# A change to a kernel

A Trainium2 kernel in raw Bass. Each change is traced through the code before it is run; then its result is given, and at the end why.

## The inputs

From the reference program:

~~~python
D_MODEL = 1024
BATCH = 1
SEQ = 256
DEPTH = 2
HEAD_DIM = 64
MLA_HEADS = 8
MLA_Q_RANK = 192
MLA_KV_RANK = 128
MLA_NOPE = 64
MLA_ROPE = 32
MLA_V = 64
ROPE_THETA = 10000.0
FOX_HEADS = 8
DSA_HEADS = 8
IDX_HEADS = 8
IDX_DIM = 32
DSA_MAX_TOPK = 256
N_BRANCH = 3
BRANCH_WIDTH = MLA_HEADS * MLA_V
D_FF = 2816
CONV_WIDTH = 3
Q_BLOCK = 128
LN_EPS = 1e-5
RMS_EPS = 1e-6
DEEPNORM_ALPHA = (2 * DEPTH) ** 0.25
DEEPNORM_BETA = (8 * DEPTH) ** -0.25
SPLIT_SIZES = (
    MLA_Q_RANK, MLA_KV_RANK, MLA_ROPE,
    FOX_HEADS * HEAD_DIM, FOX_HEADS * HEAD_DIM, FOX_HEADS * HEAD_DIM, FOX_HEADS,
    DSA_HEADS * HEAD_DIM, HEAD_DIM, HEAD_DIM,
    IDX_HEADS * IDX_DIM, IDX_DIM, IDX_HEADS,
    N_BRANCH * D_MODEL,
)
D_IN = sum(SPLIT_SIZES)
kernel_name = 'hybrid_mla_fox_dsa_deepnorm'
_drawn_inputs = setup_inputs
def setup_inputs(seed: int = 0) -> dict:
    key = jax.random.key(seed)
    ks = jax.random.split(key, 20)
    f32 = jnp.float32
    nrm = lambda k, shape, scale: jax.random.normal(k, shape, f32) * scale
    x = nrm(ks[0], (BATCH, SEQ, D_MODEL), 1.0)
    start = jax.random.randint(ks[1], (BATCH, 1), 0, 1024, dtype=jnp.int32)
    positions = start + jnp.arange(SEQ, dtype=jnp.int32)[None, :]
    w_in = nrm(ks[2], (DEPTH, D_MODEL, D_IN), D_MODEL ** -0.5)
    b_gate = nrm(ks[3], (DEPTH, N_BRANCH, D_MODEL), 0.02)
    b_forget = 1.0 + 3.0 * jax.random.uniform(ks[4], (DEPTH, FOX_HEADS), f32)
    mla_q_norm = 1.0 + nrm(ks[5], (DEPTH, MLA_Q_RANK), 0.02)
    mla_kv_norm = 1.0 + nrm(ks[6], (DEPTH, MLA_KV_RANK), 0.02)
    mla_w_uq = nrm(ks[7], (DEPTH, MLA_Q_RANK, MLA_HEADS * (MLA_NOPE + MLA_ROPE)), MLA_Q_RANK ** -0.5)
    mla_w_ukv = nrm(ks[8], (DEPTH, MLA_KV_RANK, MLA_HEADS * (MLA_NOPE + MLA_V)), MLA_KV_RANK ** -0.5)
    w_branch = nrm(ks[9], (DEPTH, N_BRANCH, BRANCH_WIDTH, D_MODEL), DEEPNORM_BETA * BRANCH_WIDTH ** -0.5)
    w_out = nrm(ks[10], (DEPTH, D_MODEL, D_MODEL), DEEPNORM_BETA * D_MODEL ** -0.5)
    ln1_g = 1.0 + nrm(ks[11], (DEPTH, D_MODEL), 0.02)
    ln1_b = nrm(ks[12], (DEPTH, D_MODEL), 0.02)
    ffn_w_up = nrm(ks[13], (DEPTH, D_MODEL, 2 * D_FF), D_MODEL ** -0.5)
    ffn_conv_w = nrm(ks[14], (DEPTH, CONV_WIDTH, D_FF), CONV_WIDTH ** -0.5)
    ffn_conv_b = nrm(ks[15], (DEPTH, D_FF), 0.02)
    ffn_w_down = nrm(ks[16], (DEPTH, D_FF, D_MODEL), DEEPNORM_BETA * D_FF ** -0.5)
    ln2_g = 1.0 + nrm(ks[17], (DEPTH, D_MODEL), 0.02)
    ln2_b = nrm(ks[18], (DEPTH, D_MODEL), 0.02)
    return {'x': x, 'positions': positions, 'w_in': w_in, 'b_gate': b_gate, 'b_forget': b_forget,
            'mla_q_norm': mla_q_norm, 'mla_kv_norm': mla_kv_norm, 'mla_w_uq': mla_w_uq, 'mla_w_ukv': mla_w_ukv,
            'w_branch': w_branch, 'w_out': w_out, 'ln1_g': ln1_g, 'ln1_b': ln1_b,
            'ffn_w_up': ffn_w_up, 'ffn_conv_w': ffn_conv_w, 'ffn_conv_b': ffn_conv_b, 'ffn_w_down': ffn_w_down,
            'ln2_g': ln2_g, 'ln2_b': ln2_b}
def setup_inputs(seed=0):
    import zlib
    import numpy as np
    out = dict(_drawn_inputs(seed))
    spreads = {}
    factors = {'b_gate': 8.0, 'mla_q_norm': 8.0, 'mla_kv_norm': 8.0, 'ffn_conv_b': 8.0}
    for name, (base, spread) in spreads.items():
        noise = np.random.default_rng([zlib.crc32(name.encode()), seed]).standard_normal(out[name].shape)
        drawn = base * np.exp(spread * noise) if base else spread * noise
        out[name] = __import__('jax').numpy.asarray(drawn.astype(out[name].dtype))
    for name, factor in factors.items():
        out[name] = (out[name] * factor).astype(out[name].dtype)
    return out
~~~

## The kernel

This version passes the check below. Parts that the changes do not touch are left out, as marked.

~~~python
from contextlib import ExitStack
import numpy as np
import concourse.bass as bass
from concourse import mybir
F32 = mybir.dt.float32
F32R = mybir.dt.float32r
BF16 = mybir.dt.bfloat16
I32 = mybir.dt.int32
ACT = mybir.ActivationFunctionType
ALU = mybir.AluOpType
AX = mybir.AxisListType
P = 128
T = 256
NT = T // P
DM = 1024
KD = DM // P
H = 8
NB = 3
HD = 64
ROPE = 32
# ... lines 21 to 38 left out
ZW = Z_IW + IH
PANEL = 2048
A_AT, FV_AT, FQ_AT, UQ_AT, FK_AT, KEYS_AT, IQ_AT, UKV_AT, SQ_AT = 0, 2, 4, 6, 7, 9, 10, 11, 12
GATE_AT = 14
BR_AT = GATE_AT + NB * KD // 2
OUT_AT = BR_AT + 2 * NB
UP_AT = OUT_AT + 4
DOWN_AT = UP_AT + FT
DOWN_K = [4, 3, 3, 3, 3, 3, 3]
NP = DOWN_AT + 2 * len(DOWN_K)
NGATED = 4
PADS = (48, 24, 112, 48, 208)
NHI, NLO = 4, 6
EARLY = (A_AT, A_AT + 1)
FIRST_SHIFT = 32
SKEWED = 4
UP_BY_TOKEN = 3
MASKED = 1e30
LOWEST = -3.0e38
TAKEN = -3.3e38
SLOTS = NB * H
PAIRS = SLOTS // 2
FOX, MLA, DSA = 0, 1, 2
W_BRANCH = (1, 0, 2)
# ... lines 63 to 68 stand in the diff
B_NOPE, B_ROPE = (0, 1), 2
B_VALUES = (2, 3)
B_TURNED_Q, B_TURNED_K = 5, 4
B_CUM = 4
B_INDEX = (0, 1, 2, 3)
B_PROJ = (4, 5, 7)
B_R = ((2, 3), (0, 1))
B_X = ((4, 5), (6, 7))
B_VEC = (4, 3)
B_UP = (6, 7, 4, 5)
B_UP_TOK = (2, 0, 4)
FEATURES = ((FQ_AT, 2), (FQ_AT + 1, 2), (FK_AT, 2), (FK_AT + 1, 2), (KEYS_AT, 1), (IQ_AT, 2), (SQ_AT, 2), (SQ_AT + 1, 2))
FEATURE_NO = {p: sum(n for q, n in FEATURES if q < p) for p, _ in FEATURES}
FEATURE_TILES = sum(n for _, n in FEATURES)
BY_DVE = {FK_AT, FK_AT + 1, KEYS_AT}
PER = dict(
    weights_hi=NP, weights_lo=NP, panel_used=NP, first_hi=3, first_lo=3, third_hi=1, third_lo=1,
    x_ready_0=4, x_ready_1=4, x_turned=4 * NT, x_hi_ready=4 * NT, x_lo_ready=4 * NT,
# ... lines 87 to 94 left out
    index_product=NT, index_relu_ready=NT, index_masked=NT, selection_ready=1,
    gate_product=SLOTS // 2, gate_ready=SLOTS, query_rope_turned=1, key_rope_turned=1, query_rope_ready=1, key_rope_ready=1, key_ropes_ready=1,
# ... lines 97 to 101 left out
    residual_product=4, variances_ready=2 * NT, deviations_ready=2 * NT, up_tokens_product=UP_BY_TOKEN, up_tokens_ready=NT * UP_BY_TOKEN, up_turned=UP_BY_TOKEN,
    conv_first_tap=FT, conv_ready=FT, gelu_ready=FT, hidden_ready=FT, hidden_hi_ready=FT, hidden_lo_ready=FT,
)
def build_program(nc, x, positions, w_in, b_gate, b_forget, q_norm, kv_norm, w_uq, w_ukv, w_branch, w_out,
                  ln1_g, ln1_b, w_up, conv_w, conv_b, w_down, ln2_g, ln2_b, out):
    ctx = ExitStack()
    with ctx:
# ... lines 109 to 114 left out
        s_panel_used = sem("panel_used")
# ... lines 116 to 123 left out
        s_x_lo_ready = sem("x_lo_ready")
# ... lines 125 to 157 left out
        s_index_relu_ready = sem("index_relu_ready")
        s_index_masked = sem("index_masked")
        s_selection_ready = sem("selection_ready")
        s_gate_product = sem("gate_product")
        s_gate_ready = sem("gate_ready")
# ... lines 163 to 186 left out
        s_up_tokens_ready = sem("up_tokens_ready")
# ... lines 188 to 194 left out
        loaded = [ctx.enter_context(nc.semaphore(f"w_loaded{i}")) for i in range(NLO + len(EARLY))]
# ... lines 196 to 206 left out
        def at(name, l, count):
            return l * PER[name] + count
# ... lines 209 to 218 left out
        def slot_of(l, p, n):
            return n + p - A_AT if is_early(l, p) else turn_of(l, p) % n
# ... lines 221 to 227 left out
        ps = ctx.enter_context(nc.psum_tensor("ps", [P, 8, 512], F32))
        with ExitStack() as over:
            raw = over.enter_context(nc.sbuf_tensor("raw", [P, NLO, PANEL], F32))
        w_lo = sb("w_lo", [P, NLO, PANEL], F32R)
        w_hi = sb("w_hi", [P, NHI, PANEL], F32R)
        x_tok = sb("x_tok", [P, NT, DM])
        sb("beside_x", [P, PADS[0]])
        xt_hi = sb("xt_hi", [P, KD, T], F32R)
        xt_lo = sb("xt_lo", [P, KD, T], F32R)
# ... lines 237 to 262 left out
        with ExitStack() as att:
# ... lines 264 to 321 left out
            with ExitStack() as heads:
                sh = sized(heads)
                prob = sh("prob", [P, 2, 2, 3 * P])
# ... lines 325 to 329 left out
        with ExitStack() as ffn:
# ... lines 331 to 337 left out
            u_tok = sf("u_tok", [P, NT, UP_BY_TOKEN, 2 * P])
# ... lines 339 to 360 left out
        SPAN = (slice(0, P), slice(P, 3 * P))
# ... lines 362 to 369 left out
        def panel_raw(l, p):
            if is_early(l, p):
                return early_raw[:, p - A_AT, :]
            return raw[:, slot_of(l, p, NLO), FIRST_SHIFT if p in EARLY else 0:]
        def panel_lo(l, p):
            if is_early(l, p):
                return early_lo[:, p - A_AT, :]
            return w_lo[:, slot_of(l, p, NLO), FIRST_SHIFT if p in EARLY else 0:]
        def panel_hi(l, p):
            if is_early(l, p):
                return early_hi[:, p - A_AT, :]
            return w_hi[:, slot_of(l, p, NHI), FIRST_SHIFT if p in EARLY else 0:]
# ... lines 382 to 399 left out
        def even_slot_pair(s, lag):
            i, odd = divmod(s - lag, 2)
            return [i] if not odd and 0 <= i < PAIRS else []
        def fourth_slot_pairs(s, lag):
            return [i // 2 for i in even_slot_pair(s, lag) if i % 2]
        def spread_rows(w, a):
            return w[HD * a:HD * a + HD]
        def x_half(t, half):
            k = KD // 2
            return ((slice(None), slice(k * half, k * half + k), slice(P * t, P * t + P)),
                    ps[:, B_X[t][half], :].rearrange("p (k t) -> p k t", t=P))
        def by_head(w, n):
            return w.rearrange("p (h n) -> p h n", n=n)
        def plain_psum(a):
            return ps[HD * a:HD * a + HD, B_NOPE[0]:B_NOPE[1] + 1, :].rearrange("p b (j t) -> p (b j) t", j=2)
        def plain(w, a):
# ... lines 416 to 421 stand in the diff
        def loads(l, p):
            if (l, p) == (0, A_AT + 1):
                return 1
            if p in (A_AT, A_AT + 1):
                return len(TOK_COLS) + (1 if (l, p) != (0, 0) else 0)
            return {KEYS_AT: 3, UQ_AT: 4}.get(p, 2)
        def loaded_count(l, p):
            return 16 * sum(loads(*divmod(g, NP)) for g in range(l * NP + p + 1)
                            if slot_of(*divmod(g, NP), NLO) == slot_of(l, p, NLO))
        def weight_rows(w, l, r0, nr, c0, ncol):
            return w[bass.ds(l, 1), r0:r0 + nr, c0:c0 + ncol].rearrange("a (k p) n -> p (a k) n", p=P)
        def view(flat, k, ncol, k0=0, nk=None):
            nk = k - k0 if nk is None else nk
            return flat[:, 0:k * ncol].rearrange("p (k n) -> p k n", k=k)[:, k0:k0 + nk, :]
        def halves(l, p):
            s = panel_raw(l, p)
# ... lines 438 to 478 left out
            if p < UP_AT:
                kh, c = divmod(p - OUT_AT, 2)
                return cut(w_out, 512 * kh, 4, 512 * c, 512)
            if p < DOWN_AT:
                return up_halves(l, s, p - UP_AT)
# ... lines 484 to 510 left out
        def _(sp):
# ... lines 512 to 515 left out
            (dst, src), values_in = first_panel(0)[:2]
            sp.dma_start(dst[:, 0:1, :], src[:, 0:1, :]).then_inc(s_first_in, 16)
            sp.dma_start(*values_in).then_inc(s_first_in, 16)
            sp.dma_start(dst[:, 1:2, :], src[:, 1:2, :]).then_inc(s_second_in, 16)
            for dst, src in first_panel(1)[:2]:
                sp.dma_start(dst, src).then_inc(loaded[slot_of(0, 0, NLO)], 16)
# ... lines 522 to 527 left out
            sp.dma_start(*more).then_inc(loaded[slot_of(0, 1, NLO)], 16)
            for l in range(DEPTH):
                for p in range(NP):
                    if used_before(l, p, NLO):
                        sp.wait_ge(s_panel_used, used_before(l, p, NLO))
                    for dst, src in halves(l, p) if (l, p) not in ((0, 0), (0, 1)) else []:
                        sp.dma_start(dst, src).then_inc(loaded[slot_of(l, p, NLO)], 16)
# ... lines 535 to 544 left out
        def _(pe):
            def product(dst, a_hi, a_lo, b_hi, b_lo, first, last):
                pe.matmul(dst, a_hi, b_hi, start=first, stop=False)
                pe.matmul(dst, a_hi, b_lo, start=False, stop=False)
                return pe.matmul(dst, a_lo, b_hi, start=False, stop=last)
# ... lines 550 to 552 left out
            def token_half(l, p, t, k_of, nk, ncol, lhs, dst, first, last):
                whi, wlo = view(panel_hi(l, p), nk, ncol), view(panel_lo(l, p), nk, ncol)
                tok = slice(P * t, P * t + P)
                for k in range(nk):
                    ins = product(dst, lhs[0][:, k_of + k, tok], lhs[1][:, k_of + k, tok], whi[:, k, :], wlo[:, k, :],
                                  first and k == 0, last and k == nk - 1)
                return ins
            def by_token(l, p, k_of, nk, ncol, lhs, banks, first, last):
                pe.wait_ge(s_weights_lo, at("weights_lo", l, p + 1))
                for t in range(NT):
                    yield t, token_half(l, p, t, k_of, nk, ncol, lhs, ps[:, banks[t], 0:ncol], first, last)
            def one_token_first(l, panels, lhs, turn):
                for t in range(NT):
                    for n, (p, c, k_of, nk, first, last) in enumerate(panels):
# ... lines 567 to 570 left out
                        elif n == turn:
                            turn_x(*(later(l, p, NP - p) if p >= DOWN_AT else (l, 1)), 0)
                        ins = token_half(l, p, t, k_of, nk, 512, lhs, ps[:, B_R[c][t], :], first, last)
                        if t == 1:
                            ins.then_inc(s_panel_used, 1)
                        elif last:
# ... lines 577 to 580 left out
            def turn_x(l, j, t, parts=range(2)):
                for half in parts:
                    if l == 0 and j == 0:
                        pe.wait_ge(s_x_in[2 * half + t], 16)
                    elif t == 0:
# ... lines 586 to 596 left out
            def first_token_panel():
                whi, wlo = view(panel_hi(0, A_AT), 4, ZW), view(panel_lo(0, A_AT), 4, ZW)
                for t in range(NT):
                    pe.wait_ge(s_x_lo_ready, t + 1)
                    for k in range(4):
# ... lines 602 to 611 left out
                        tok = slice(P * t, P * t + P)
                        ins = product(ps[:, B_TOK[0][t], 0:ZW], xt_hi[:, k, tok], xt_lo[:, k, tok], whi[:, k, :], wlo[:, k, :],
                                      k == 0, False)
                ins.then_inc(s_panel_used, 1)
            def second_token_panel():
                whi, wlo = view(panel_hi(0, A_AT + 1), 4, ZW), view(panel_lo(0, A_AT + 1), 4, ZW)
                for k in range(4):
# ... lines 619 to 622 left out
                    for t in range(NT):
                        if k == 0:
                            pe.wait_ge(s_x_lo_ready, NT + t + 1)
                        tok = slice(P * t, P * t + P)
                        ins = product(ps[:, B_TOK[0][t], 0:ZW], xt_hi[:, 4 + k, tok], xt_lo[:, 4 + k, tok], whi[:, k, :],
                                      wlo[:, k, :], False, k == 3)
                        if k == 3 and t == 0:
                            ins.then_inc(s_tokens_product, 1)
                ins.then_inc(s_panel_used, 1)
            def token_panel(l, chunk, half):
                if chunk == 0:
                    pe.wait_ge(s_x_lo_ready, at("x_lo_ready", l, 4))
                first, ncol = ((A_AT, ZW), (FV_AT, H * HD))[chunk]
                for t, ins in by_token(l, first + half, 4 * half, 4, ncol, (xt_hi, xt_lo), B_TOK[chunk], half == 0, half == 1):
                    if half == 1 and t == 0:
                        ins.then_inc(s_tokens_product, 1)
                ins.then_inc(s_panel_used, 1)
            def token_panel_half(l, t, chunk, half):
                first, ncol = ((A_AT, ZW), (FV_AT, H * HD))[chunk]
                if t == 0:
                    pe.wait_ge(s_weights_lo, at("weights_lo", l, first + half + 1))
                pe.wait_ge(s_x_lo_ready, at("x_lo_ready", l, 2 * t + half + 1))
                ins = token_half(l, first + half, t, 4 * half, 4, ncol, (xt_hi, xt_lo), ps[:, B_TOK[chunk][t], 0:ncol],
                                 half == 0, half == 1)
                if t == 1:
                    ins.then_inc(s_panel_used, 1)
                elif half == 1:
# ... lines 650 to 657 left out
            def feature_panel(l, p):
# ... lines 659 to 661 left out
                whi, wlo = view(panel_hi(l, p), KD, w), view(panel_lo(l, p), KD, w)
                for i in range(n):
# ... lines 664 to 666 left out
                    for k in range(KD):
                        ins = product(feature_psum(p, i), whi[:, k, cols], wlo[:, k, cols], xt_hi[:, k, :], xt_lo[:, k, :],
# ... lines 669 to 671 left out
                    else:
                        ins.then_inc(s_panel_used, 1)
# ... lines 674 to 680 left out
            def mla_queries(l):
                p = UQ_AT
                whi, wlo = panel_hi(l, p), panel_lo(l, p)
# ... lines 684 to 688 left out
                for t in range(NT):
                    tok, dst = slice(P * t, P * t + P), ps[:, B_ROPE, T * t:T * t + T]
                    both = slice(more + H * HD, more + H * QK)
                    product(dst, c_hi[:, 0, tok], c_lo[:, 0, tok], whi[:, rope], wlo[:, rope], True, False)
                    pe.matmul(dst, c_hi[:, 2, tok], whi[:, both], start=False, stop=False)
                    ins = pe.matmul(dst, c_lo[:, 2, tok], whi[:, both], start=False, stop=True)
                ins.then_inc(s_mla_q_product, 1)
                for j in range(4):
                    cols, dst = slice(P * j, P * j + P), ps[:, B_NOPE[j // 2], T * (j % 2):T * (j % 2) + T]
                    both = slice(more + P * j, more + P * j + P)
                    product(dst, whi[:, cols], wlo[:, cols], c_hi[:, 0, :], c_lo[:, 0, :], True, False)
                    pe.matmul(dst, whi[:, both], c_hi[:, 2, :], start=False, stop=False)
                    ins = pe.matmul(dst, whi[:, both], c_lo[:, 2, :], start=False, stop=True)
                ins.then_inc(s_panel_used, 1)
            def mla_keys(l):
                p = UKV_AT
                whi, wlo = panel_hi(l, p), panel_lo(l, p)
                pe.wait_ge(s_mla_q_ready, at("mla_q_ready", l, NT))
                pe.wait_ge(s_weights_lo, at("weights_lo", l, p + 1))
                for t in range(NT):
                    tok = slice(P * t, P * t + P)
                    product(ps[:, B_VALUES[t], :], c_hi[:, 1, tok], c_lo[:, 1, tok], whi[:, 512:1024], wlo[:, 512:1024],
                            True, True).then_inc(s_mla_kv_product, 1)
                for j in range(4):
                    cols = slice(P * j, P * j + P)
                    ins = product(ps[:, B_NOPE[j // 2], T * (j % 2):T * (j % 2) + T], whi[:, cols], wlo[:, cols],
                                  c_hi[:, 1, :], c_lo[:, 1, :], True, True)
                ins.then_inc(s_panel_used, 1)
            def gate_tile(l, s):
# ... lines 718 to 724 left out
                whi, wlo = view(panel_hi(l, p), KD, T), view(panel_lo(l, p), KD, T)
                cols = slice(P * (s % 2), P * (s % 2) + P)
                for k in range(KD):
                    ins = product(ps[:, B_GATE[s % 2], 0:T], whi[:, k, cols], wlo[:, k, cols],
                                  xt_hi[:, k, :], xt_lo[:, k, :], k == 0, k == KD - 1)
                if s % 2:
                    ins.then_inc(s_panel_used, 1)
# ... lines 732 to 739 left out
            def index_logits(l, t):
# ... lines 741 to 746 left out
                else:
                    pe.wait_ge(s_index_relu_ready, at("index_relu_ready", l, 1))
                keys = P * (t + 1)
                for j in range(2):
                    for i in range(4):
                        rows = slice(IDIM * i, IDIM * i + IDIM)
                        ins = pe.matmul(ps[:, B_INDEX[i], keys * j:keys * j + keys], iq_t[rows, j, P * t:P * t + P],
                                        ik_t[rows, 0:keys], start=True, stop=True)
                ins.then_inc(s_index_product, 1)
            def turn_query_rope(l):
                pe.wait_ge(s_queries_rotated, at("queries_rotated", l, 1))
                for g in range(2):
                    for t in range(NT):
                        ins = pe.transpose(ps[:, B_TURNED_Q, T * g + P * t:T * g + P * t + P], q_rope[:, t, P * g:P * g + P], ident[:])
                ins.then_inc(s_query_rope_turned, 1)
            def turn_key_rope(l):
                pe.wait_ge(s_decay_ready, at("decay_ready", l, 1))
                pe.wait_ge(s_rotated, at("rotated", l, 1))
                for t in range(NT):
                    ins = pe.transpose(ps[0:ROPE, B_TURNED_K, P * t:P * t + P], kr[:, t, :], ident[:])
# ... lines 767 to 776 stand in the diff
                for t in range(NT):
                    for a in range(2):
                        if b == MLA:
                            q, k = qm_t[0:QK, 2 * j + a, :], km_t[0:QK, 2 * j + a, :]
                        elif b == FOX:
# ... lines 782 to 788 stand in the diff
                if i > 0:
                    pe.wait_ge(s_turned_even_ready, at("turned_even_ready", l, i))
                    pe.wait_ge(s_turned_odd_ready, at("turned_odd_ready", l, i))
                for a in range(2):
                    pe.wait_ge(s_probs_normed, at("probs_normed", l, 2 * i + a + 1))
                    for c in range(3):
                        ins = pe.transpose(ps[:, B_PT[a], P * c:P * c + P], prob[:, i % 2, a, P * c:P * c + P], ident[:])
                    ins.then_inc(s_probs_turned, 1)
            def values(l, g):
                pe.wait_ge(s_turned_even_ready, at("turned_even_ready", l, 2 * g + 2))
                pe.wait_ge(s_turned_odd_ready, at("turned_odd_ready", l, 2 * g + 2))
                if g > 0:
                    pe.wait_ge(s_outputs_lo_ready, at("outputs_lo_ready", l, g))
                for i in (2 * g, 2 * g + 1):
                    b, j = divmod(i, 4)
                    dst = ps[:, B_O, T * (i % 2):T * (i % 2) + T]
# ... lines 805 to 813 left out
            def branch_panel(l, q, tiles=range(4)):
                n, c = divmod(q, 2)
                whi, wlo = panel(l, BR_AT + q, 4, 512)
                if c == 0 and 0 in tiles:
                    pe.wait_ge(s_outputs_lo_ready, at("outputs_lo_ready", l, 2 * (n + 1)))
                for jj in tiles:
# ... lines 820 to 825 left out
                    for k in range(4):
                        cols = slice(P * jj, P * jj + P)
                        ins = product(dst, whi[:, k, cols], wlo[:, k, cols], *outputs(4 * n + k), k == 0, k == 3)
                    if jj < 3:
                        ins.then_inc(s_proj_product, 1)
                    else:
                        ins.then_inc(s_panel_used, 1)
            def ffn_up(l, f):
                pe.wait_ge(s_weights_lo, at("weights_lo", l, UP_AT + f + 1))
                if f >= len(B_UP):
                    pe.wait_ge(s_hidden_ready, at("hidden_ready", l, f - len(B_UP) + 1))
                whi, wlo = view(panel_hi(l, UP_AT + f), KD, 2 * P), view(panel_lo(l, UP_AT + f), KD, 2 * P)
                for i in range(2):
                    for k in range(KD):
                        cols = slice(P * i, P * i + P)
                        ins = product(ps[:, B_UP[f % len(B_UP)], T * i:T * i + T], whi[:, k, cols], wlo[:, k, cols],
                                      xt_hi[:, k, :], xt_lo[:, k, :], k == 0, k == KD - 1)
                ins.then_inc(s_panel_used, 1)
            def up_by_token(l, t, f, turn):
                if t == 0:
                    pe.wait_ge(s_weights_lo, at("weights_lo", l, UP_AT + f + 1))
                else:
                    pe.wait_ge(s_up_tokens_ready, at("up_tokens_ready", l, f + 1))
                whi, wlo = view(panel_hi(l, UP_AT + f), KD, 2 * P), view(panel_lo(l, UP_AT + f), KD, 2 * P)
                tok = slice(P * t, P * t + P)
                for k in range(KD):
                    if f == 0 and k % 4 == 0:
                        pe.wait_ge(s_x_lo_ready, at("x_lo_ready", l, 4 + 2 * t + k // 4 + 1))
                    if turn and k == KD // 2:
                        turn_x(l, 1, 1, (0,))
                    ins = product(ps[:, B_UP_TOK[f], 0:2 * P], xt_hi[:, k, tok], xt_lo[:, k, tok], whi[:, k, :], wlo[:, k, :],
                                  k == 0, k == KD - 1)
                if t == 0:
                    ins.then_inc(s_up_tokens_product, 1)
                else:
                    ins.then_inc(s_panel_used, 1)
                if turn:
                    turn_x(l, 1, 1, (1,))
            def turn_up(l, f):
                pe.wait_ge(s_up_tokens_ready, at("up_tokens_ready", l, UP_BY_TOKEN + f + 1))
                for i in range(2):
                    for t in range(NT):
                        ins = pe.transpose(ps[:, B_UP[f % len(B_UP)], T * i + P * t:T * i + P * t + P],
                                           u_tok[:, t, f, P * i:P * i + P], ident[:])
                ins.then_inc(s_up_turned, 1)
            pe.wait_ge(s_const, N_CONST)
            for l in range(DEPTH):
                if l == 0:
                    keep_clock_up(B_X[1][1], 8)
                    turn_x(l, 0, 0, (0,))
                    keep_clock_up(B_X[1][1], 20)
                    first_token_panel()
                    second_token_panel()
                    token_panel(l, 1, 0)
                    token_panel(l, 1, 1)
                    turn_vectors(l)
                    pe.wait_ge(s_vectors_ready, at("vectors_ready", l, 1))
# ... lines 883 to 896 left out
                feature_panel(l, FQ_AT + 1)
                mla_queries(l)
                feature_panel(l, FK_AT)
                decay_sums(l)
                turn_query_rope(l)
                feature_panel(l, FK_AT + 1)
                feature_panel(l, KEYS_AT)
                turn_key_rope(l)
                feature_panel(l, IQ_AT)
                mla_keys(l)
                feature_panel(l, SQ_AT)
                index_logits(l, 0)
                feature_panel(l, SQ_AT + 1)
                index_logits(l, 1)
                for s in range(LAST_SLOT + 1):
                    if s < SLOTS:
# ... lines 913 to 920 stand in the diff
                        if s < SLOTS:
                            pe.transpose(ps[:, B_QK, 0:P], ident[:], ident[:])
                        else:
                            pe.wait_ge(s_maxima_ready, at("maxima_ready", l, SLOTS))
                            pe.transpose(ps[:, B_S[0], 0:P], ident[:], ident[:])
                        values(l, g)
                    if SLOTS <= s:
                        branch_panel(l, s - SLOTS, (2, 3))
                for q in range(LAST_SLOT - SLOTS + 1, 2 * NB):
                    branch_panel(l, q)
                one_token_first(l, [(OUT_AT + i, i % 2, 4 * (i // 2), 4, i < 2, i >= 2) for i in range(4)], (mg_hi, mg_lo), 2)
                for f in range(UP_BY_TOKEN):
                    up_by_token(l, 0, f, f == UP_BY_TOKEN - 1)
                for f in range(UP_BY_TOKEN):
                    up_by_token(l, 1, f, False)
                turn_up(l, 0)
                turn_up(l, 1)
                ffn_up(l, 3)
                turn_up(l, 2)
                for f in range(4, FT):
                    ffn_up(l, f)
                ng = len(DOWN_K)
                for c in range(2):
                    for g in range(ng if c == 0 else ng - SKEWED):
                        k0, nk = sum(DOWN_K[:g]), DOWN_K[g]
                        if c == 0:
                            pe.wait_ge(s_hidden_lo_ready, at("hidden_lo_ready", l, k0 + nk))
                        for t, ins in by_token(l, DOWN_AT + ng * c + g, k0, nk, 512, (ht_hi, ht_lo), B_R[c],
                                               g == 0, g == ng - 1):
                            if g == ng - 1 and t == 0:
                                ins.then_inc(s_residual_product, 1)
                        ins.then_inc(s_panel_used, 1)
                one_token_first(l, [(NP - ng + g, 1, sum(DOWN_K[:g]), DOWN_K[g], False, g == ng - 1)
                                    for g in range(ng - SKEWED, ng)], (ht_hi, ht_lo), SKEWED - 1 if l < DEPTH - 1 else None)
        @block.scalar
        def _(act):
            def split_hi(l, p):
                if l == DEPTH:
                    return
                act.wait_ge(loaded[slot_of(l, p, NLO)], loaded_count(l, p))
                if used_before(l, p, NHI):
                    act.wait_ge(s_panel_used, used_before(l, p, NHI))
                for n, cols in panel_extents(p):
                    ins = act.activation(panel_hi(l, p)[0:n, cols], panel_raw(l, p)[0:n, cols], ACT.Copy)
                ins.then_inc(s_weights_hi, 1)
            def x_hi(l, j, t, parts=range(2)):
                for half in parts:
                    act.wait_ge(s_x_turned, at("x_turned", l, x_order(l, j, t, half) + 1))
                    dst, src = x_half(t, half)
                    act.activation(xt_hi[dst], src, ACT.Copy).then_inc(s_x_hi_ready, 1)
            def tokens_out(l, chunk):
                dst = (z1, fv)[chunk][:, 0, :]
                act.wait_ge(s_tokens_product, at("tokens_product", l, chunk + 1))
                act.activation(dst, ps[:, B_TOK[chunk][0], 0:dst.shape[-1]], ACT.Copy).then_inc(s_tokens_even_ready, 1)
            def features_out(l, p):
                dst, scale, at0 = {FQ_AT: (fq_t, -HD ** -0.5, 0), FQ_AT + 1: (fq_t, -HD ** -0.5, 2), IQ_AT: (iq_t, 1.0, 0),
                                   SQ_AT: (sq_t, -HD ** -0.5, 0), SQ_AT + 1: (sq_t, -HD ** -0.5, 2)}[p]
                first = {FQ_AT: 1, FQ_AT + 1: 2, IQ_AT: 5, SQ_AT: 6, SQ_AT + 1: 7}[p]
                for i in range(2):
                    if i == 0:
                        act.wait_ge(s_feature_product, at("feature_product", l, first))
                    else:
                        act.wait_ge(s_panel_used, at("panel_used", l, p + 1))
                    act.activation(dst[:, at0 + i, :], feature_psum(p, i), ACT.Copy, scale=scale).then_inc(s_features_by_act, 1)
            def decay_out(l):
                act.wait_ge(s_decay_product, at("decay_product", l, 1))
                act.activation(cum[:], ps[:, B_CUM, 0:2 * H].rearrange("p (t h) -> p t h", t=NT),
                               ACT.Copy).then_inc(s_decay_ready, 1)
# ... lines 989 to 1000 left out
            def index_relu(l, t):
# ... lines 1002 to 1004 left out
                act.activation(dst[:], ps[:, B_INDEX[0]:B_INDEX[-1] + 1, 0:n], ACT.Relu).then_inc(s_index_relu_ready, 1)
            def gate(l, s):
                if s % 2 == 1:
                    act.wait_ge(s_panel_used, at("panel_used", l, GATE_AT + s // 2 + 1))
# ... lines 1009 to 1012 left out
            def query_rope_out(l):
                act.wait_ge(s_query_rope_turned, at("query_rope_turned", l, 1))
                for r in range(4):
                    src = ps[ROPE * r:ROPE * r + ROPE, B_TURNED_Q, :].rearrange("p (g t) -> p g t", g=2)
                    ins = act.activation(qm_t[HD:QK, r:H:4, :], src, ACT.Copy)
                ins.then_inc(s_query_rope_ready, 1)
            def key_rope_out(l):
                act.wait_ge(s_key_rope_turned, at("key_rope_turned", l, 1))
                act.activation(km_t[HD:QK, 0, :], ps[0:ROPE, B_TURNED_K, 0:T], ACT.Copy).then_inc(s_key_rope_ready, 1)
            def softmax_exp(l, i, a):
                act.wait_ge(s_maxima_ready, at("maxima_ready", l, 2 * i + a + 1))
                for t in range(NT):
                    p = prob[:, i % 2, a, SPAN[t]]
                    ins = act.activation(p, p, ACT.Exp, scale=-1.0, bias=least[:, i % 2, a, t:t + 1],
                                         accum_out=rsum[:, i % 2, a, t:t + 1])
                ins.then_inc(s_probs_ready, 1)
            def probs_odd_out(l, i):
                act.wait_ge(s_probs_turned, at("probs_turned", l, 2 * i + 2))
                act.activation(turned(i)[:, 1, :], ps[:, B_PT[1], 0:3 * P], ACT.Copy).then_inc(s_turned_odd_ready, 1)
            def outputs_hi(l, g):
                act.wait_ge(s_pairs_output, at("pairs_output", l, g + 1))
                act.activation(two_outputs(g)[0], ps[:, B_O, :].rearrange("p (i t) -> p i t", i=2),
                               ACT.Copy).then_inc(s_outputs_hi_ready, 1)
            def merged_hi(l, j):
                act.wait_ge(s_merged_added, at("merged_added", l, (NB - 2) * KD + j + 1))
                act.activation(mg_hi[:, j, :], merged[:, j, :], ACT.Copy, scale=0.5).then_inc(s_merged_hi_ready, 1)
            def deviation(l, j, t):
                act.wait_ge(s_variances_ready, at("variances_ready", l, NT * j + t + 1))
                act.activation(dev[:, t:t + 1], mv[:, t, 1:2], ACT.Sqrt, bias=eps[:, 0:1]).then_inc(s_deviations_ready, 1)
            def up_tokens_out(l, t, f):
                if t == 0:
                    act.wait_ge(s_up_tokens_product, at("up_tokens_product", l, f + 1))
                else:
                    act.wait_ge(s_panel_used, at("panel_used", l, UP_AT + f + 1))
                act.activation(u_tok[:, t, f, :], ps[:, B_UP_TOK[f], 0:2 * P], ACT.Copy).then_inc(s_up_tokens_ready, 1)
            def conv_first(l, f, buf):
                if f < UP_BY_TOKEN:
                    act.wait_ge(s_up_turned, at("up_turned", l, f + 1))
                else:
                    act.wait_ge(s_panel_used, at("panel_used", l, UP_AT + f + 1))
                act.activation(cv[:, buf, :], ps[:, B_UP[f % len(B_UP)], 0:T], ACT.Copy,
                                   scale=column(vec_t, V_CW + 2 * FT, f)).then_inc(s_conv_first_tap, 1)
            def gelu(l, f, buf, first):
                act.wait_ge(s_conv_ready, at("conv_ready", l, f + 1))
                if not first:
                    act.wait_ge(s_hidden_ready, at("hidden_ready", l, f - 1))
                act.activation(ge[:, buf, :], cv[:, buf, :], ACT.Gelu, bias=column(vec_t, V_CB, f)).then_inc(s_gelu_ready, 1)
            def hidden_hi(l, f, buf):
                act.wait_ge(s_hidden_ready, at("hidden_ready", l, f + 1))
                act.activation(tile_at(ht_hi, f), hf[:, buf, :], ACT.Copy).then_inc(s_hidden_hi_ready, 1)
            def load_vectors(l):
                one = bass.ds(l, 1)
                for dst, src in (
                    (vecs[V_CW:V_CB, :], conv_w[one].rearrange("a j (f n) -> (a j f) n", n=P)),
# ... lines 1067 to 1072 left out
                ):
                    act.dma_start(dst, src).then_inc(s_vecs, 16)
# ... lines 1075 to 1078 left out
            for dst, src in first_panel(0)[2:]:
                act.dma_start(dst, src).then_inc(s_first_in, 16)
            act.wait_ge(s_setup, 1)
            act.activation(scratch[:, 0:1], eps[:, 0:1], ACT.Copy)
            for dst, src in first_panel(1)[2:]:
                act.dma_start(dst, src).then_inc(loaded[slot_of(0, 0, NLO)], 16)
            for dst, src in halves(0, 1)[3:]:
                act.dma_start(dst, src).then_inc(s_third_in, 16)
            for l in range(DEPTH):
                if l == 0:
                    for part, cols in enumerate(FIRST_PARTS):
# ... lines 1090 to 1093 left out
                        elif part == 1:
                            act.wait_ge(s_second_in, 16)
                        else:
                            act.wait_ge(loaded[slot_of(0, 0, NLO)], loaded_count(0, 0))
                        ins = act.activation(panel_hi(0, 0)[:, cols], panel_raw(0, 0)[:, cols], ACT.Copy)
# ... lines 1099 to 1104 left out
                    for half, cols in enumerate(PANEL_HALVES):
                        if half == 0:
                            act.wait_ge(s_third_in, 16 * len(TOK_COLS))
                        else:
                            act.wait_ge(loaded[slot_of(0, 1, NLO)], loaded_count(0, 1))
                        ins = act.activation(panel_hi(0, 1)[:, cols], panel_raw(0, 1)[:, cols], ACT.Copy)
# ... lines 1111 to 1120 left out
                for p in range(GATE_AT):
                    for q in split_behind(l, p):
                        split_hi(l, q)
                    if p == (FV_AT + 1 if l == 0 else 0):
                        act.wait_ge(s_vectors_turned, at("vectors_turned", l, 1))
                        act.activation(vec_t[:], ps[:, B_VEC[l], 0:P], ACT.Copy).then_inc(s_vectors_ready, 1)
# ... lines 1127 to 1146 left out
                    if p == 4:
                        act.wait_ge(s_latents_scaled, at("latents_scaled", l, 1))
                        act.activation(c_hi[:, 0:2, :], c_f[:, 0:2, :], ACT.Copy)
                        act.activation(c_hi[0:QR - P, 2, :], c_f[0:QR - P, 2, :], ACT.Copy)
                        act.activation(c_hi[QR - P:P, 2, :], c_f[0:QR - P, 2, :], ACT.Copy).then_inc(s_latents_hi, 1)
                    if p == UQ_AT:
# ... lines 1153 to 1156 left out
                        act.activation(q_rope[:], ps[:, B_ROPE, :].rearrange("p (t n) -> p t n", t=NT),
                                       ACT.Copy, scale=-QK ** -0.5).then_inc(s_mla_q_ready, 1)
                        act.wait_ge(s_panel_used, at("panel_used", l, UQ_AT + 1))
                        for a in range(2):
                            ins = act.activation(plain(qm_t, a), plain_psum(a), ACT.Copy, scale=-QK ** -0.5)
                        ins.then_inc(s_mla_q_ready, 1)
                    if p == UKV_AT:
                        act.wait_ge(s_mla_kv_product, at("mla_kv_product", l, 1))
                        act.activation(v_tok[:, 0, :], ps[:, B_VALUES[0], :], ACT.Copy).then_inc(s_mla_kv_even_ready, 1)
                        act.wait_ge(s_panel_used, at("panel_used", l, UKV_AT + 1))
                        act.activation(plain(km_t, 0), plain_psum(0), ACT.Copy).then_inc(s_mla_kv_even_ready, 1)
# ... lines 1168 to 1177 left out
                for s in range(LAST_SLOT + 1):
                    for i in even_slot_pair(s, LAG_T + 1):
                        probs_odd_out(l, i)
                    for i in even_slot_pair(s, LAG_E):
# ... lines 1182 to 1208 left out
                split_hi(l, UP_AT)
                split_hi(l, UP_AT + 1)
                x_hi(l, 1, 0)
                split_hi(l, UP_AT + 2)
                split_hi(l, UP_AT + 3)
# ... lines 1214 to 1218 left out
                for f in range(UP_BY_TOKEN):
                    up_tokens_out(l, 1, f)
                    if f == 0:
                        split_hi(l, UP_AT + 4)
                for f in range(FT):
                    if f >= 3:
                        split_hi(*later(l, UP_AT + f, 2))
# ... lines 1226 to 1254 left out
        def _(dve):
# ... lines 1256 to 1264 left out
            def x_lo(l, j, t, half):
                dve.wait_ge(s_x_hi_ready, at("x_hi_ready", l, x_order(l, j, t, half) + 1))
                dst, src = x_half(t, half)
                dve.tensor_tensor(xt_lo[dst], src, xt_hi[dst].bitcast(F32), ALU.subtract).then_inc(s_x_lo_ready, 1)
            def tokens_out(l, chunk):
                dst = (z1, fv)[chunk][:, 1, :]
                dve.wait_ge(s_panel_used, at("panel_used", l, 2 * chunk + 2))
                dve.tensor_copy(dst, ps[:, B_TOK[chunk][1], 0:dst.shape[-1]]).then_inc(s_tokens_odd_ready, 1)
            def fox_keys(l, p):
                for i in range(2):
                    if i == 0:
                        dve.wait_ge(s_feature_product, at("feature_product", l, 3 + p - FK_AT))
                    else:
                        dve.wait_ge(s_panel_used, at("panel_used", l, p + 1))
                    dve.tensor_copy(fk_t[:, 2 * (p - FK_AT) + i, :], feature_psum(p, i)).then_inc(s_features_by_dve, 1)
            def shared_keys(l):
                dve.wait_ge(s_panel_used, at("panel_used", l, KEYS_AT + 1))
# ... lines 1282 to 1316 left out
            def rotate(first, second, c, s, tmp, out1, out2):
                for i, (a, b) in enumerate(((first, c), (second, s), (first, s), (second, c))):
# ... lines 1319 to 1341 left out
            def take_eight(l, n):
# ... lines 1343 to 1345 left out
                dve.drain()
                dve.max(top8[:], ixw[:, SPAN[t]])
                dve.drain()
                dve.match_replace(ixw[:, SPAN[t]], top8[:], ixw[:, SPAN[t]], TAKEN)
            def selection(l):
                dve.drain()
                dve.tensor_scalar(selm[:], ixw[:], (LOWEST + TAKEN) / 2, MASKED, ALU.is_gt, ALU.mult)
                dve.drain()
                dve.tensor_tensor(selm[:], selm[:], mask3[:], ALU.add)
            def row_least(l, i):
                b, j = divmod(i, 4)
                dve.wait_ge(s_scores_ready, at("scores_ready", l, i + 1))
                if i >= 2:
                    dve.wait_ge(s_probs_turned, at("probs_turned", l, 2 * i - 2))
                if i == 0:
                    dve.wait_ge(s_decay_masked, at("decay_masked", l, 1))
# ... lines 1362 to 1375 stand in the diff
                            more = decay_first[:, h, :] if t == 0 else decay[:, h, :]
                        else:
                            more = (None, mask3, selm)[b][:, SPAN[t]]
                        ins = dve.tensor_tensor_reduce(dst, src, more, 1.0, 3.0e38, ALU.add, ALU.min,
                                                       accum_out=least[:, i % 2, a, t:t + 1])
                    ins.then_inc(s_maxima_ready, 1)
            def normalise(l, i):
                dve.wait_ge(s_probs_ready, at("probs_ready", l, 2 * i + 2))
                dve.reciprocal(rinv[:, i % 2, :, :], rsum[:, i % 2, :, :])
                dve.drain()
                for a in range(2):
                    for t in range(NT):
                        p = prob[:, i % 2, a, SPAN[t]]
                        ins = dve.tensor_scalar(p, p, rinv[:, i % 2, a, t:t + 1], None, ALU.mult)
                    ins.then_inc(s_probs_normed, 1)
            def probs_even_out(l, i):
                dve.wait_ge(s_probs_turned, at("probs_turned", l, 2 * i + 1))
                dve.tensor_copy(turned(i)[:, 0, :], ps[:, B_PT[0], 0:3 * P]).then_inc(s_turned_even_ready, 1)
            def outputs_lo(l, g):
                dve.wait_ge(s_outputs_hi_ready, at("outputs_hi_ready", l, g + 1))
                hi, lo = two_outputs(g)
                dve.tensor_tensor(lo, ps[:, B_O, :].rearrange("p (i t) -> p i t", i=2), hi.bitcast(F32),
                                  ALU.subtract).then_inc(s_outputs_lo_ready, 1)
            def merge(l, q, tiles=range(4)):
# ... lines 1400 to 1402 left out
                for jj in tiles:
                    u, gate = KD * n + 4 * c + jj, KD * W_BRANCH[n] + 4 * c + jj
                    if jj == 3:
                        dve.wait_ge(s_panel_used, at("panel_used", l, BR_AT + q + 1))
# ... lines 1407 to 1417 left out
            def residual(l, j, c, t):
# ... lines 1419 to 1422 left out
                else:
                    p = DOWN_AT + len(DOWN_K) * (c + 1) - 1 if j else OUT_AT + 2 + c
                    dve.wait_ge(s_panel_used, at("panel_used", l, p + 1))
# ... lines 1426 to 1456 left out
            def hidden(l, f, buf, first):
                dve.wait_ge(s_gelu_ready, at("gelu_ready", l, f + 1))
                if not first:
# ... lines 1460 to 1473 left out
            for l in range(DEPTH):
# ... lines 1475 to 1503 left out
                for p in range(GATE_AT):
# ... lines 1505 to 1525 left out
                    if p == UKV_AT:
                        dve.wait_ge(s_mla_kv_product, at("mla_kv_product", l, 2))
                        dve.tensor_copy(v_tok[:, 1, :], ps[:, B_VALUES[1], :]).then_inc(s_mla_kv_odd_ready, 1)
                        dve.wait_ge(s_panel_used, at("panel_used", l, p + 1))
# ... lines 1530 to 1539 left out
                for s in range(LAST_SLOT + 1):
                    for i in even_slot_pair(s, LAG_T + 1):
                        if i < PAIRS - 1:
                            probs_even_out(l, i)
                    for i in even_slot_pair(s, LAG_E):
# ... lines 1545 to 1547 left out
                    for i in even_slot_pair(s, LAG_E + 1):
# ... lines 1549 to 1592 left out
                split_lo(l, UP_AT)
                x_lo(l, 1, 0, 0)
                x_lo(l, 1, 0, 1)
                split_lo(l, UP_AT + 1)
                residual(l, 0, 0, 1)
                split_lo(l, UP_AT + 2)
# ... lines 1599 to 1601 left out
                split_lo(l, UP_AT + 3)
                split_lo(l, UP_AT + 4)
                for f in range(FT):
                    if f >= 3:
                        split_lo(*later(l, UP_AT + f, 2))
# ... lines 1607 to 1635 left out
        def _(pool):
# ... lines 1637 to 1680 left out
            for l in range(DEPTH):
# ... lines 1682 to 1688 left out
                for t in range(NT):
                    pool.wait_ge(s_index_relu_ready, at("index_relu_ready", l, t + 1))
                    rel, keys = (rel_first, rel_second)[t], P * (t + 1)
                    for h in range(IH):
                        w = z1[:, t, Z_IW + h:Z_IW + h + 1]
                        r = rel[:, h % 4, keys * (h // 4):keys * (h // 4) + keys]
                        if h == 0:
                            pool.tensor_scalar(ix[:, SPAN[t]], r, w, 1.0, ALU.mult, ALU.mult)
                        else:
                            pool.tensor_scalar(r, r, w, 1.0, ALU.mult, ALU.mult)
                    for h in range(1, IH):
                        r = rel[:, h % 4, keys * (h // 4):keys * (h // 4) + keys]
                        pool.drain()
                        pool.tensor_tensor(ix[:, SPAN[t]], ix[:, SPAN[t]], r, ALU.add)
                    pool.drain()
                    pool.affine_select(out=ixw[:, SPAN[t]], in_=ix[:, SPAN[t]], compare_op=ALU.is_ge, fill=LOWEST,
# ... lines 1705 to 1723 left out
~~~

## The check

Each version is built for the chip and then run in the instruction-level simulator with its race detector on. The run must end, and the outputs must be finite and agree with the reference within bounds. A version can fail by a data race, a semaphore race, a deadlock, NaN or inf, wrong values, a read of memory that it has not written, or a refusal by the build. The simulator fills memory that was never written with NaN and refuses most reads of bytes that still belong to an earlier tile. The race detector takes semaphore waits and drains, with what follows from them, as order. Queue order serves between TensorE's matmuls and transposes, except in the row-tile case below; on another engine it does not order a compute instruction's write after an earlier compute instruction's read, whatever the distance. It also counts as data races, when nothing orders them, two engines on one PSUM bank and 32-partition quadrant, reads included; two matmuls from different row tiles of one tiling mode into one bank and quadrant; and two Pool instructions in which different Q7 cores both read or both write the same 16 partitions, the cores being counted from each operand's start partition. A wait on an engine's compute instruction covers its earlier compute instructions. Most reads of SBUF or PSUM bytes last written under another tensor's name are refused, padding included.

## Change 1, to the kernel above

~~~diff
--- before.py
+++ after.py
@@ -63,6 +63,7 @@
 LAG_S, LAG_E, LAG_T, LAG_V = 1, 2, 3, 4
 LAST_SLOT = 2 * (PAIRS - 1) + LAG_V
 B_S, B_PT, B_GATE, B_O, B_QK = (0, 1), (2, 3), (4, 5), 6, 7
+B_S_MORE = (4, 7)
 B_TOK = ((0, 1), (2, 3))
 B_LAT = (4, 5)
 B_FEAT = (6, 7)
@@ -416,6 +417,16 @@
             return w[0:HD, a:H:2, :]
         def proj_psum(u):
             return ps[:, B_PROJ[u % len(B_PROJ)], 0:T]
+        def second_of_visit(i):
+            return i % 2 == 1 and i // 4 != MLA
+        def visit_pairs(i):
+            if second_of_visit(i):
+                return []
+            return [i, i + 1] if second_of_visit(i + 1) else [i]
+        def scores_psum(i, a, t):
+            if not second_of_visit(i):
+                return ps[:, B_S[a], SPAN[t]]
+            return ps[:, B_S[a], 3 * P:4 * P] if t == 0 else ps[:, B_S_MORE[a], 2 * P:4 * P]
         def feature_psum(p, i):
             return ps[:, B_FEAT[(FEATURE_NO[p] + i) % 2], 0:T]
         inv_freq = (np.float32(THETA) ** (-np.arange(HALF, dtype=np.float32) / np.float32(HALF))).astype(np.float32)
@@ -767,10 +778,10 @@
                 ins.then_inc(s_key_rope_turned, 1)
             def scores(l, i):
                 b, j = divmod(i, 4)
-                if i > 0:
+                if i == 0:
+                    pe.wait_ge(s_index_relu_ready, at("index_relu_ready", l, NT))
+                elif not second_of_visit(i):
                     pe.wait_ge(s_maxima_ready, at("maxima_ready", l, 2 * i))
-                else:
-                    pe.wait_ge(s_index_relu_ready, at("index_relu_ready", l, NT))
                 if b == MLA and j == 0:
                     pe.wait_ge(s_query_rope_ready, at("query_rope_ready", l, 1))
                     pe.wait_ge(s_key_ropes_ready, at("key_ropes_ready", l, 1))
@@ -782,7 +793,7 @@
                             q, k = spread_rows(fq_t, a)[:, j, :], spread_rows(fk_t, a)[:, j, :]
                         else:
                             q, k = spread_rows(sq_t, a)[:, j, :], spread_rows(sk_t, a)
-                        ins = pe.matmul(ps[:, B_S[a], SPAN[t]], q[:, P * t:P * t + P], k[:, 0:P * (t + 1)],
+                        ins = pe.matmul(scores_psum(i, a, t), q[:, P * t:P * t + P], k[:, 0:P * (t + 1)],
                                         start=True, stop=True)
                 ins.then_inc(s_scores_ready, 1)
             def turn_probs(l, i):
@@ -913,8 +924,9 @@
                         gate_tile(l, s)
                     if SLOTS <= s:
                         branch_panel(l, s - SLOTS, (0, 1))
-                    for i in even_slot_pair(s, LAG_S):
-                        scores(l, i)
+                    for first in even_slot_pair(s, LAG_S):
+                        for i in visit_pairs(first):
+                            scores(l, i)
                     for i in even_slot_pair(s, LAG_T):
                         turn_probs(l, i)
                     for g in fourth_slot_pairs(s, LAG_V):
@@ -1362,14 +1374,14 @@
                 for a in range(2):
                     h = 2 * j + a
                     for t in range(NT):
-                        src, dst = ps[:, B_S[a], SPAN[t]], prob[:, i % 2, a, SPAN[t]]
+                        src, dst = scores_psum(i, a, t), prob[:, i % 2, a, SPAN[t]]
                         if b == DSA:
                             dve.scalar_tensor_tensor(dst, dist[:, t, 0:P * (t + 1)], 2.0 ** -(8 * (h + 1) / H), src,
                                                      ALU.mult, ALU.add)
                     if b == DSA:
                         dve.drain()
                     for t in range(NT):
-                        src, dst = ps[:, B_S[a], SPAN[t]], prob[:, i % 2, a, SPAN[t]]
+                        src, dst = scores_psum(i, a, t), prob[:, i % 2, a, SPAN[t]]
                         if b == DSA:
                             src = dst
                         if b == FOX:
~~~

### Trace

1. The hunks, in order.
- Constants: `B_S_MORE = (4, 7)`. Bank 4 is also `B_GATE[0]` and in `B_PROJ`; bank 7 is also `B_QK` and in `B_PROJ`.
- Helpers: `second_of_visit`, `visit_pairs`, `scores_psum`; the last adds columns 384:512 of banks 0 and 1, and columns 256:512 of banks 4 and 7.
- `scores`, waits: the `s_maxima_ready` wait is dropped for second pairs.
- `scores`, matmul: the destination becomes `scores_psum(i, a, t)`.
- TensorE slot loop: `scores` runs for each pair of `visit_pairs(first)`.
- `row_least` on VectorE: `src` becomes `scores_psum(i, a, t)` in both loops.

2. Indices. `PAIRS` = 24 // 2 = 12, `LAST_SLOT` = 22 + 4 = 26. `second_of_visit(i)` holds for i = 1, 3, 9, 11; pairs 4 to 7 are MLA. `even_slot_pair(s, 1)` gives pair i at s = 2i + 1. The new schedule is s = 1: pairs 0, 1; s = 3: none; s = 5: pairs 2, 3; s = 9, 11, 13, 15: pairs 4, 5, 6, 7 (for i = 7, `second_of_visit(8)` is false); s = 17: pairs 8, 9; s = 21: pairs 10, 11. Every pair is issued once, in ascending order, so `s_scores_ready` still counts 12 per layer and value i + 1 still means pair i.

3. Shapes. For a second pair, t = 0 has `k[:, 0:P]`, 128 columns, into `3 * P:4 * P`; t = 1 has 256 columns into `2 * P:4 * P`. Both end at column 512, inside one bank of `ps` ([P, 8, 512] fp32). VectorE reads them as its single PSUM input with widths equal to `SPAN[t]`. The bytes are written by `scores` under the name `ps` before `row_least` waits for i + 1. These operands are legal and written.

4. Does VectorE read banks 0 and 1 while TensorE writes the second pair? `scores(l, 0)` ends with `ins.then_inc(s_scores_ready, 1)` on the matmul t = 1, a = 1 into bank 1, columns 128:384. `row_least(l, 0)` waits `dve.wait_ge(s_scores_ready, at("scores_ready", l, i + 1))`, value 1, and, since i == 0, `s_decay_masked`. It then reads bank 0 columns 0:128 and 128:384, then bank 1, on all 128 partitions.

TensorE goes straight to `scores(l, 1)`. There i = 1: `i == 0` is false, `not second_of_visit(1)` is false, b = FOX, so no wait is issued. Its first matmuls (t = 0) write bank 0 and bank 1, columns 384:512, on all 128 partitions. Before the change this pair waited `s_maxima_ready` ≥ 2, which is raised by the last reads of `row_least(l, 0)`.

Could another wait order them? `s_scores_ready` ≥ 1 covers pair 0 and earlier TensorE work only. `s_decay_masked` is not raised by these matmuls: no such increment is in `scores`, and TensorE's next instructions after the visit are `gate_tile(l, 2)`. The VectorE call site of `row_least` (lines 1545 to 1547) is left out, and the diff does not touch it. In the other direction TensorE waits on nothing between the two pairs. So the writes of pair 1 and the reads of pair 0 share banks 0 and 1 and all four quadrants, with no order. The Trainium skill, "PSUM — Partial Sum Buffer", states that a different address in the same bank and quadrant still collides, and the check counts two engines on one bank and quadrant as a data race. This occurs first at l = 0, s = 1.

5. The middle and last visits. At s = 5, `scores(l, 2)` waits `s_maxima_ready` ≥ 4, covering reads of pairs 0 and 1. `scores(l, 3)` waits nothing, while `row_least(l, 2)` itself waits for `s_scores_ready` ≥ 3 and `s_probs_turned` ≥ 2 (raised at s = 3). At s = 21, pair 11 writes banks 0 and 1 with no wait in `scores`. The visit at s = 1 carries the fault.

6. Bank 4 against the gates. `gate_tile(l, s)` writes `ps[:, B_GATE[s % 2], 0:T]`, bank 4 for even s. At s = 0 the gate tile is written and ScalarE's `gate(l, 0)` reads it. At s = 1 pair 1 (t = 1, a = 0) writes bank 4 columns 256:512 with no wait in `scores`. At s = 4 `gate_tile` writes bank 4 again, while `row_least(l, 1)` reads columns 256:512 there. The waits of `gate_tile` (lines 718 to 724) and the read in `gate` (1009 to 1012) are left out and unchanged by the diff. The printed lines show no guard for this new reader against `gate_tile` at s = 4, so a second bank conflict is likely but is not needed for the verdict.

7. Bank 7. `pe.transpose(ps[:, B_QK, 0:P], ident[:], ident[:])` runs for `fourth_slot_pairs(s, 4)`: s = 6 gives i = 1, g = 0; then s = 10, 14, 18, 22. Pair 3 is written at s = 5, and `row_least(l, 3)` reads bank 7 columns 256:512 after `s_probs_turned` ≥ 4, raised by `turn_probs(l, 1)` at s = 5. The transpose at s = 6 has no wait before it, and the last printed `s_maxima_ready` wait was ≥ 4, whereas pair 3's reads end at 8.

8. Row tiles between matmuls. For FOX and DSA, `spread_rows(w, a)` starts at partition 64a, so a picks the row tile. With a = 0 the banks are 0 and 4, with a = 1 banks 1 and 7. No bank receives both row tiles from the score matmuls of a visit, which closes this for `scores` itself.

9. Accumulation bits. Each score matmul has `start=True, stop=True`, clearing bits of its bank and leaving data. TensorE matmuls complete in program order, as the Trainium skill, "TensorE: Matmul & The Clock Gate", states. At s = 1 the gate groups in banks 4 and 5 are closed by `k == KD - 1` before `scores` begins. No open group is disturbed.

10. Deadlock. `scores(l, 2)` at s = 5 needs `row_least(l, 1)`, which itself waits only for `s_scores_ready` ≥ 2, raised at s = 1. `scores(l, 4)` at s = 9 needs maxima 8, hence `s_probs_turned` ≥ 4 from s = 5. The remaining waits sit where they were and increments only come earlier, so no cycle forms in the printed lines.

11. Weighing. Shapes, counts and operands hold, so the build should accept the kernel. The fault of step 4 is an absence of order that holds on every schedule and is met at layer 0, slot 1. The conflicts on bank 4 (step 6, partly unseen) are of the same kind and rank behind it. The forecast is a data race: TensorE writing banks 0 and 1 for pair 1 while VectorE reads pair 0 from those banks.

Verdict before the run: it fails with a data race (chance of passing: 4 in 100).

### Result

The version failed with a data race.

~~~text
PsumBankConflict: PSUM bank conflict (core 0): PE WRITE(ps) and the earlier Activation READ(ps) both use PSUM bank 4, partitions 0-31, and nothing orders them: the earlier instruction is Activation instruction #83 and engine PE is only synchronized with Activation instructions through #81.
Prior Instruction I-7321 : ACT Activation wait:S[gate_product]>=1 out=[dt.float32@gates_early_set:[[3072, 128], [1, 256]]] in=[dt.float32@ps_set+2048:[[4096, 128], [1, 256]], dt.float32@bg2_set:[[24, 128], [1, 1]], 0.5, 0] func=ActivationFunctionType.Tanh  update:S[gate_ready]++1
Current Instruction I-1201 :  PE Matmult out=[dt.float32@ps_set+2304:[[4096, 128], [1, 256]]] in=[dt.float32@fk_t_set+256:[[1024, 64], [1, 256]], dt.float32@fq_t_set+384:[[1024, 64], [1, 128]]] start_tensor_calc=True stop_tensor_calc=True tile_size=(64, 128) tile_position=(0, 0) 
~~~

## Trying a fix

Step 6 found this bank 4 conflict: ACT instruction #83 is `gate(l, 0)` reading offset 2048, and PE, synchronized through #81, writes offset 2304 for pair 1. Step 4 names the same slip in banks 0 and 1; `B_PROJ` repeats it at slot 24. Repair needs one gate bank and waits.

~~~diff
--- before.py
+++ after.py
@@ -63,6 +63,6 @@
 LAG_S, LAG_E, LAG_T, LAG_V = 1, 2, 3, 4
 LAST_SLOT = 2 * (PAIRS - 1) + LAG_V
-B_S, B_PT, B_GATE, B_O, B_QK = (0, 1), (2, 3), (4, 5), 6, 7
-B_S_MORE = (4, 7)
+B_S, B_PT, B_GATE, B_O, B_QK = (0, 1), (2, 3), (4, 4), 6, 7
+B_S_MORE = (5, 7)
 B_TOK = ((0, 1), (2, 3))
 B_LAT = (4, 5)
@@ -922,6 +922,11 @@
                 for s in range(LAST_SLOT + 1):
                     if s < SLOTS:
+                        if s > 0:
+                            pe.wait_ge(s_gate_ready, at("gate_ready", l, s))
                         gate_tile(l, s)
                     if SLOTS <= s:
+                        if s == SLOTS:
+                            pe.wait_ge(s_gate_ready, at("gate_ready", l, SLOTS))
+                            pe.wait_ge(s_maxima_ready, at("maxima_ready", l, SLOTS))
                         branch_panel(l, s - SLOTS, (0, 1))
                     for first in even_slot_pair(s, LAG_S):
@@ -932,5 +937,7 @@
                     for g in fourth_slot_pairs(s, LAG_V):
                         if s < SLOTS:
-                            pe.transpose(ps[:, B_QK, 0:P], ident[:], ident[:])
+                            if g > 0:
+                                pe.wait_ge(s_outputs_lo_ready, at("outputs_lo_ready", l, g))
+                            pe.transpose(ps[:, B_O, 0:P], ident[:], ident[:])
                         else:
                             pe.wait_ge(s_maxima_ready, at("maxima_ready", l, SLOTS))
@@ -1367,5 +1374,5 @@
             def row_least(l, i):
                 b, j = divmod(i, 4)
-                dve.wait_ge(s_scores_ready, at("scores_ready", l, i + 1))
+                dve.wait_ge(s_scores_ready, at("scores_ready", l, i + 2 if second_of_visit(i + 1) else i + 1))
                 if i >= 2:
                     dve.wait_ge(s_probs_turned, at("probs_turned", l, 2 * i - 2))
~~~

Gates keep bank 4, each waiting for the previous gate's read. Banks 5 and 7 hold second pairs until `row_least` ends; the transpose moves to bank 6 behind `outputs_lo_ready`. VectorE starts a visit only after both pairs are written, and the projections wait for the last reads. The main new risk is a deadlock if left-out ScalarE lines place a gate behind work of a later slot; a left-out user of `B_GATE` is a smaller one. Chance of passing: 70 in 100.

The patched version passed the check.

The run confirms that the patched version ends with right values and no race or deadlock, so gates on bank 4 alone fit the left-out lines; it was not run on a chip. The patch cures the fault and keeps the two-pair visits. It gives up the alternation of gate banks and VectorE's start on a visit's first pair before the second is written. That `B_PROJ` repeats the slip at slot 24 leans on left-out lines of `branch_panel`. No hunk was tested alone.

## Why change 1 failed

The deciding rule comes from the check and from the Trainium skill, "PSUM — Partial Sum Buffer": two engines may not use one bank and 32-partition quadrant unordered, even on disjoint columns. Before the change, score matmuls stayed in banks 0 and 1, behind the `s_maxima_ready` wait for every pair after the first. Reuse of bank 4 by the next gate tile was likely ordered in the left-out lines of `gate_tile`. By the same page a chip would be harmed whenever the accesses overlap: the run ends with status 1004, and colliding readers mostly get wrong data.

The trace in hindsight. The class was reached through a different pair than the reported one. Step 4 rested on TensorE against VectorE in banks 0 and 1. That order is missing in the printed code, but no message names it. Step 6 held the reported pair: the gate read of bank 4, then pair 1's write "with no wait in `scores`".

Step 11 says the conflicts on bank 4 "rank behind it"; the bank 4 conflict was reported first. The message settles one part of step 6: nothing left out orders the gate read before pair 1's write. The pair that step 6 called likely, `gate_tile(l, 4)` writing bank 4 against the read in `row_least(l, 1)`, is named by no message. The patched version moves or orders all of these accesses and passes. Its run does not show which of the added waits the check needs.

To carry over. When a change sends matmul output into spare columns of a PSUM bank, list every ScalarE and VectorE access to that bank in the quadrants written that may overlap the matmul, earlier readers included, and find what orders each one: a TensorE wait that covers an earlier access, or a wait of the other engine on the matmul, as `row_least` has in the patch. Disjoint columns within one bank and quadrant give no protection.
